# A change to a kernel

A Trainium2 kernel in Tile. Each change is traced through the code before it is run; then its result is given, and at the end why.

## The inputs

From the reference program:

~~~python
D_MODEL = 1024
BATCH = 1
SEQ = 1024
DEPTH = 1
MEM_LEN = 256
D_MIX = D_MODEL
D_SGU = D_MIX // 2
SGU_HEADS = 4
SGU_HEAD_DIM = D_SGU // SGU_HEADS
CHUNK = 128
D_RWKV = D_MIX - D_SGU
RWKV_HEAD_DIM = 64
RWKV_HEADS = D_RWKV // RWKV_HEAD_DIM
DECAY_LORA = 64
ICL_LORA = 64
C_SGU = 3 * D_SGU
C_RWKV = 4 * D_RWKV + DECAY_LORA + ICL_LORA
C_IN = C_SGU + C_RWKV
XATTN_HEADS = 4
XATTN_HEAD_DIM = D_MODEL // XATTN_HEADS
RMS_EPS = 1e-6
LN_EPS = 1e-5
GN_EPS = 64e-5
kernel_name = 'hybrid_sgu_rwkv7_memxattn'
_first_inputs = setup_inputs
~~~

The reference program's inputs, by name, type and shape:

~~~text
x: float32 [1, 1024, 1024]
mem: float32 [1, 256, 1024]
ln_mix_g: float32 [1, 1024]
w_in: float32 [1, 1024, 3712]
sgu_ln_g: float32 [1, 512]
sgu_ln_b: float32 [1, 512]
sgu_ws: float32 [1, 4, 128, 128]
sgu_bs: float32 [1, 4, 128]
sgu_out_g: float32 [1, 512]
rw_mu: float32 [1, 2176]
rw_w0: float32 [1, 512]
rw_w2: float32 [1, 64, 512]
rw_a0: float32 [1, 512]
rw_a2: float32 [1, 64, 512]
rw_k_k: float32 [1, 512]
rw_k_a: float32 [1, 512]
rw_r_k: float32 [1, 8, 64]
rw_gn_g: float32 [1, 512]
rw_gn_b: float32 [1, 512]
w_out: float32 [1, 1024, 1024]
ln_x_g: float32 [1, 1024]
ln_mem_g: float32 [1, 1024]
w_q: float32 [1, 1024, 1024]
w_kv: float32 [1, 1024, 2048]
w_o: float32 [1, 1024, 1024]
ln_f_g: float32 [1024]
~~~

## The kernel

This version passes the check below. Parts that the changes do not touch are left out, as marked.

~~~python
from contextlib import ExitStack, nullcontext
import math
from itertools import chain
import concourse.bass as bass
import concourse.tile as tile
from concourse import mybir
from concourse._compat import with_exitstack
F32 = mybir.dt.float32
F32R = mybir.dt.float32r
AF = mybir.ActivationFunctionType
ALU = mybir.AluOpType
AX = mybir.AxisListType
PSUM = bass.MemoryType.PSUM
DRAM = bass.MemoryType.DRAM
P = 128
T = 1024
KT = 8
HT = 512
C = 64
NC = HT // C
NPAIR = 4
LOGA = math.exp(-0.5)
SHIFT = 19.4
W_RAW = 3
QC = 4
NRA = 3
W_Y1 = (0.0, 0.03)
W_G = (0.01, 0.18)
W_T0 = (0.28, 0.40)
W_Y0 = (0.55, 0.57)
W_T1 = (0.58, 0.68)
W_S = (0.64, 1.0)
W_E = (0.30, 0.98)
W_F = (0.08, 0.36)
W_C = (0.0, 1.0)
N_PROJ = (14, 28, 28)
W_HL = 3
N_KV = (11, 14)
N_AHEAD = 3
N_X = 3
P_RAW = 4
P_HL = 2
LAG = 2
W_KF = (0, 0.858)
W_VF = (0.5, 1.1)
W_TH = (0.454, 0.7)
W_TP = (0.874, 0.894)
W_X0 = (0.072, 1.092)
W_X1 = (0.0, 1.0)
CST = {}
_o = 0
for _n, _w in (("ident", 128), ("blk", 128), ("blk2", 2), ("mask_r", 64), ("mask_a", 64),
               ("m16", 64), ("m32", 64), ("causal", 128), ("ones", 128),
               ("id16", 256), ("rmask", 512)):
    CST[_n] = (_o, _w)
    _o += _w
CST_W = _o
CST_1 = CST["id16"][0]
VEC = {}
# ... lines 60 to 64 left out
VEC_W = _o
@with_exitstack
def tile_hybrid_block(ctx: ExitStack, tc: tile.TileContext, x, xT, mem, memT, cst_d, vec_d, w_sv, w_blk, w2_d, a2_d,
                      wsT_d, bs_d, w_out_d, w_qT_d, w_kv_d, w_o_d, lnf_d, out):
    nc = tc.nc
    const = ctx.enter_context(tc.tile_pool(name="const", bufs=1))
    big = ctx.enter_context(tc.tile_pool(name="big", bufs=1))
    wp = ctx.enter_context(tc.tile_pool(name="wp", bufs=1))
    psA = ctx.enter_context(tc.tile_pool(name="psA", bufs=3, space=PSUM))
    psB = ctx.enter_context(tc.tile_pool(name="psB", bufs=1, space=PSUM))
    psC = ctx.enter_context(tc.tile_pool(name="psC", bufs=1, space=PSUM))
    dram = ctx.enter_context(tc.tile_pool(name="dram", bufs=1, space=DRAM))
    def mm_ps():
        return psA.tile([P, 512], F32, name="mm")
    def co_ps():
        return psB.tile([P, 512], F32, name="co", bufs=2)
    def cb_ps():
        return psB.tile([P, 512], F32, name="cb")
    def ce_ps():
        return psB.tile([P, 512], F32, name="co", bufs=2)
    cst = const.tile([P, CST_1], F32, name="cst")
    vec = const.tile([P, VEC_W], F32, name="vec")
    nc.sync.dma_start(out=vec, in_=vec_d)
    def cs_(n):
        o, w = CST[n]
        return cst[:, o:o + w]
    def vc(n, i):
        o, _ = VEC[n]
        return vec[:, o + i:o + i + 1]
    def vcs(n):
        o, w = VEC[n]
        return vec[:, o:o + w]
    ident = cs_("ident")
    ones = cs_("ones")
    mhalf = const.tile([P, 16], F32, name="mhalf")
    nc.gpsimd.memset(mhalf, -0.5)
    shiftp = const.tile([P, 2], F32, name="shiftp")
    nc.gpsimd.memset(shiftp[:, 0:1], SHIFT)
    nc.gpsimd.memset(shiftp[:, 1:2], -SHIFT)
    warm = const.tile([P, 1], F32, name="warm")
    nc.scalar.activation(out=warm, in_=shiftp[:, 0:1], func=AF.Square)
    der = const.tile([P, 17 + 7 * 4], F32, name="der")
# ... lines 107 to 112 left out
    s_r = const.tile([P, 8], F32, name="s_r")
    mr = const.tile([P, 2], F32, name="mr")
    mbc = const.tile([P, 256], F32, name="mbc")
    y_scr = dram.tile([KT, P, T], F32, name="y_scr")
    kv_scr = dram.tile([16, P, 256], F32, name="kv_scr")
    def rsqrt_small(dst, src, scale, eps, pool):
        n = src.shape[-1] if len(src.shape) == 2 else None
        t = pool.tile([P, 16], F32, name="rs_t")[:, 0:n]
        nc.vector.tensor_scalar(out=t, in0=src, scalar1=scale, scalar2=eps, op0=ALU.mult, op1=ALU.add)
        nc.gpsimd.tensor_tensor(out=dst, in0=t, in1=mhalf[:, 0:n], op=ALU.pow)
    def split(hi, lo, src, eng=None):
        nc.scalar.copy(out=hi, in_=src)
        (eng or nc.vector).tensor_tensor(out=lo, in0=src, in1=hi.bitcast(F32), op=ALU.subtract)
    def fetch(src, shape):
        raw = wp.tile(shape, F32, name="w_raw", bufs=W_RAW)
        nc.sync.dma_start(out=raw, in_=src)
        return raw
    def halves(raw, shape, eng=None):
        hi = wp.tile(shape, F32R, name="w_hi", bufs=W_HL)
        lo = wp.tile(shape, F32R, name="w_lo", bufs=W_HL)
        split(hi, lo, raw, eng)
        return hi, lo
    def load_split(src, shape, eng=None):
        return halves(fetch(src, shape), shape, eng)
    def load_blk(src, eng=None):
        return [load_split(src[:, 4 * g:4 * g + 4, :], [P, 4, P], eng) for g in range(2)]
    def mm3(ps, lh, ll, rh, rl, first, last):
        nc.tensor.matmul(ps, lh, rh, start=first, stop=False)
        nc.tensor.matmul(ps, lh, rl, start=False, stop=False)
        nc.tensor.matmul(ps, ll, rh, start=False, stop=last)
    def col_sum(st, i, src):
        for j in range(2):
            nc.tensor.matmul(st[64 * j:64 * j + 64, 2 * i:2 * i + 2], src[:, 64 * j:64 * j + 64], ones[:, 0:2],
                             start=True, stop=True)
    def col_rstd(r, st, n, scale, eps, pool):
        rsqrt_small(r, st[:, 0:2 * n:2], scale, eps, pool)
    def bcast_cols(r, n, ps, pool):
        bc = pool.tile([P, 4, P], F32, name="st_bc")
        nc.scalar.copy(out=bc[:, 0:n, :], in_=r.unsqueeze(2).broadcast_to([P, n, P]))
        for i in range(n):
            nc.tensor.transpose(out=ps[:, i * P:(i + 1) * P], in_=bc[:, i, :], identity=ident)
    xh = [big.tile([P, T], F32R, name=f"xh{k}", tag=f"big0{k}") for k in range(KT)]
    xl = [big.tile([P, T], F32R, name=f"xl{k}", tag=f"big1{k}") for k in range(KT)]
    def weave(streams):
        order = sorted((lo + (hi - lo) * (i + 0.5) / max(n, 1), j)
                       for j, (g, n, lo, hi) in enumerate(streams) for i in range(n))
        for _, j in order:
            next(streams[j][0], None)
    def drain(g):
        for _ in g:
            pass
    sgv = ctx.enter_context(ExitStack())
    sv_p = sgv.enter_context(tc.tile_pool(name="sgv", bufs=1))
    vh = sv_p.tile([P, KT, 512], F32R, name="vh")
    vl = sv_p.tile([P, KT, 512], F32R, name="vl")
    vn = sv_p.tile([P, 8, 512], F32, name="vn")
    def v_tile(i):
        ps = mm_ps()
# ... lines 171 to 175 left out
        vg = sv_p.tile([P, 512], F32, name="vg", bufs=2)
        nc.scalar.activation(out=vg, in_=ps, func=AF.Gelu)
        st = sv_p.tile([P, 6], F32, name="bst", bufs=2)
        mv = sv_p.tile([P, 2], F32, name="bmv", bufs=2)
        nc.vector.bn_stats(out=st, in_=vg)
        nc.vector.bn_aggr(out=mv, in_=st)
        rs = sv_p.tile([P, 1], F32, name="brs", bufs=2)
# ... lines 183 to 186 left out
    with tc.tile_pool(name="pre", bufs=1) as pre:
        mh = pre.tile([P, KT, 256], F32R, name="mh")
        ml = pre.tile([P, KT, 256], F32R, name="ml")
        def p_fetch(b, g):
            if g == 0:
                return fetch(w_kv_d[b][:, 0:4, :], [P, 4, P])
            raw = pre.tile([P, 4, P], F32, name="p_raw", bufs=P_RAW)
            nc.sync.dma_start(out=raw, in_=w_kv_d[b][:, 4:8, :])
            return raw
        def p_halves(raw, g):
            if g == 0:
                return halves(raw, [P, 4, P])
            hi = pre.tile([P, 4, P], F32R, name="p_hi", bufs=P_HL)
            lo = pre.tile([P, 4, P], F32R, name="p_lo", bufs=P_HL)
            split(hi, lo, raw)
            return hi, lo
        xr = [[None] * 4, [None] * 4]
        def x_load(h, k2):
            xr[h][k2] = t = pre.tile([P, 2, HT], F32, name=f"xr{h}{k2}", tag=f"xr{k2}")
            nc.sync.dma_start(out=t, in_=xT[:, 2 * k2:2 * k2 + 2, h * HT:(h + 1) * HT])
        mraw = [pre.tile([P, 4, 256], F32, name=f"mraw{g}", tag=f"xr{2 + g}") for g in range(2)]
        raws = []
        for g in range(2):
            for i in range(2):
                nc.sync.dma_start(out=mraw[g][:, 2 * i:2 * i + 2, :], in_=memT[:, 4 * g + 2 * i:4 * g + 2 * i + 2, :])
                if i == 0:
                    raw = wp.tile([P, 4, P], F32, name="w_raw", bufs=W_RAW)
# ... lines 214 to 216 left out
        for kk in range(KT):
# ... lines 218 to 221 left out
            if kk % 4 == 0:
                kv0s.append(halves(raws[kk // 4], [P, 4, P]))
        def kv_gen(b, hl=None):
            ps = mm_ps()
            for g in range(2):
# ... lines 227 to 248 left out
        def kv_evac(b):
            ps = pend[b]
            pend[b] = kv = pre.tile([P, 256], F32, name="kv", bufs=3)
            nc.scalar.copy(out=kv, in_=ps[:, 0:256])
        def kv_store(b):
            nc.sync.dma_start(out=kv_scr[b], in_=pend.pop(b))
        def x_half(h):
            ts = slice(h * HT, (h + 1) * HT)
            acc = []
            for k2 in range(4):
                sq = pre.tile([P, 2, HT], F32, name="sq", bufs=3)
# ... lines 260 to 272 left out
            xs = pre.tile([P, 4], F32, name="xs")
# ... lines 274 to 286 left out
        def v_weights():
            for k in range(KT):
                split(vh[:, k, :], vl[:, k, :], fetch(w_sv[:, k, :], [P, 512]))
                yield
# ... lines 291 to 317 left out
    def z_block(b, evac):
        for _ in z_gen(b, evac):
            pass
    with tc.tile_pool(name="sgu", bufs=1) as sg_p:
        mst = sg_p.tile([P, 2], F32, name="mst")
        for i in range(2):
            mt = sg_p.tile([P, T], F32, name="ut", bufs=2)
# ... lines 325 to 334 left out
        wsm = sg_p.tile([P, 4, P], F32, name="wsm")
        nc.sync.dma_start(out=wsm, in_=wsT_d)
        nc.vector.tensor_tensor(out=wsm, in0=wsm, in1=cs_("causal").unsqueeze(1).broadcast_to([P, 4, P]), op=ALU.mult)
        bsb = sg_p.tile([P, 4, P], F32, name="bsb")
        nc.sync.dma_start(out=bsb, in_=bs_d.unsqueeze(0).broadcast_to([P, 4, P]))
        w1 = co_ps()
        nc.tensor.matmul(w1, ones, wsm.rearrange("p h t -> p (h t)"), start=True, stop=True)
# ... lines 342 to 344 left out
        acc = sg_p.tile([P, T], F32, name="acc")
        for j in range(4):
            ut = sg_p.tile([P, T], F32, name="ut", bufs=2)
            q = sg_p.tile([P, T], F32, name="q", bufs=2)
            sg = sg_p.tile([P, T], F32, name="sg", bufs=2)
            def u_evac(h, ps, ut=ut):
                nc.scalar.activation(out=ut[:, h * HT:(h + 1) * HT], in_=ps, func=AF.Gelu)
            def g_evac(h, ps, sg=sg):
                th = sg_p.tile([P, HT], F32, name="gth", bufs=2)
                nc.scalar.activation(out=th, in_=ps, func=AF.Tanh, scale=0.5)
                nc.vector.scalar_tensor_tensor(out=sg[:, h * HT:(h + 1) * HT], in0=th, scalar=1.0, in1=ps,
                                               op0=ALU.add, op1=ALU.mult)
            z_block(j, u_evac)
            z_block(4 + j, g_evac)
            for h in range(2):
                ts = slice(h * HT, (h + 1) * HT)
                sv = co_ps()
                for c in range(4):
# ... lines 363 to 365 left out
                nc.vector.scalar_tensor_tensor(out=qq.rearrange("p (c t) -> p c t", c=4),
                                               in0=sv.rearrange("p (c t) -> p c t", c=4), scalar=vc("s_lng", j),
                                               in1=bsb[:, j, :].unsqueeze(1).broadcast_to([P, 4, P]),
                                               op0=ALU.mult, op1=ALU.add)
                nc.vector.tensor_tensor(out=qq, in0=qq, in1=ut[:, ts], op=ALU.mult)
                if j == 0:
                    nc.scalar.activation(out=acc[:, ts], in_=qq, func=AF.Square)
                else:
                    sq = sg_p.tile([P, HT], F32, name="ssq", bufs=2)
# ... lines 375 to 378 left out
            nc.sync.dma_start(out=y_scr[j], in_=q)
        st = co_ps()
        for i in range(8):
            col_sum(st, i, acc[:, i * P:(i + 1) * P])
        col_rstd(s_r, st, 8, 1.0 / 512, 1e-6, sg_p)
    sgv.close()
    with tc.tile_pool(name="rw", bufs=1) as rw:
        cst2 = rw.tile([P, CST_W - CST_1], F32, name="cst2")
        nc.sync.dma_start(out=cst2, in_=cst_d[:, CST_1:CST_W])
        id16 = cst2[0:64, 0:256].rearrange("p (a b) -> p a b", a=16)
        rmask = cst2[:, 256:768]
        st_d = [rw.tile([P, P], F32, name=f"stdiag{i}") for i in range(2)]
        ab_d = [rw.tile([P, P], F32, name=f"abdiag{i}") for i in range(2)]
        for t in st_d + ab_d:
            nc.gpsimd.memset(t, 0.0)
        nt_scr = [dram.tile([2, 2, QC, C + 1, C], F32, name=f"nt_scr{i}") for i in range(2)]
        t_img = [dram.tile([2, 2, QC, C + 1, C], F32, name=f"t_img{i}") for i in range(2)]
        zero = rw.tile([P, 520], F32, name="zero", tag="E")
        nc.gpsimd.memset(zero, 0.0)
        for d in t_img:
            nc.sync.dma_start(out=bass.AP(tensor=d.tensor, offset=d.offset, ap=[[520, P], [1, 520]]), in_=zero)
        def diag(d):
            return bass.AP(tensor=d.tensor, offset=d.offset, ap=[[16 * C + 16, 64], [C, 16], [1, 16]])
        whi = [rw.tile([P, 512], F32R, name=f"whi{i}") for i in range(2)]
        wlo = [rw.tile([P, 512], F32R, name=f"wlo{i}") for i in range(2)]
        for i, wd in enumerate((w2_d, a2_d)):
            raw = rw.tile([P, 512], F32, name="lraw", tag="th1")
            nc.sync.dma_start(out=raw[0:64], in_=wd)
            nc.sync.dma_start(out=raw[64:128], in_=wd)
            nc.scalar.copy(out=whi[i], in_=raw)
            rows = slice(64 * i, 64 * i + 64)
            nc.gpsimd.memset(wlo[i][64 - 64 * i:128 - 64 * i].bitcast(F32), 0.0)
            nc.vector.tensor_tensor(out=wlo[i][rows], in0=raw[rows], in1=whi[i][rows].bitcast(F32), op=ALU.subtract)
        carry = {}
        def shift_evac(b, h, ps, dst):
            t1 = rw.tile([P, HT + 1], F32, name="t1")
            if h == 0:
                nc.gpsimd.memset(t1[:, 0:1], 0.0)
            else:
                nc.gpsimd.tensor_copy(out=t1[:, 0:1], in_=carry[b])
            nc.scalar.activation(out=t1[:, 1:HT + 1], in_=ps, func=AF.Copy, scale=vc("mu", b))
            if h == 0:
                carry[b] = rw.tile([P, 1], F32, name="carry", bufs=2)
                nc.gpsimd.tensor_copy(out=carry[b], in_=t1[:, HT:HT + 1])
            nc.vector.scalar_tensor_tensor(out=dst, in0=ps, scalar=d_mu[:, b:b + 1], in1=t1[:, 0:HT],
                                           op0=ALU.mult, op1=ALU.add)
        def gate(dst):
            th = rw.tile([P, HT], F32, name="gth", tag="t1")
            nc.scalar.activation(out=th, in_=dst, func=AF.Tanh, scale=0.5)
            nc.vector.scalar_tensor_tensor(out=dst, in0=th, scalar=1.0, in1=dst, op0=ALU.add, op1=ALU.mult)
        halves_u = [dict(p=i // 2, h=i % 2) for i in range(2 * NPAIR)]
        quarters = [dict(u=halves_u[i // 2]) for i in range(4 * NPAIR)]
        def z_evac(p, w):
            def ev(h, ps):
                u = halves_u[2 * p + h]
                u["rkvg"[w]] = dst = rw.tile([P, HT], F32, name="z" + "rkvg"[w], bufs=(5, 2, 3, 3)[w])
                shift_evac(1 + 4 * p + w, h, ps, dst)
                if w == 3:
                    gate(dst)
            return ev
        def z_stream(blocks, then):
            num = lambda pw: 9 + 4 * pw[0] + pw[1]
            nxt = load_blk(w_blk[num(blocks[0])])
            for n, pw in enumerate(blocks):
                cur, nxt, raws = nxt, [], []
                for h in range(2):
                    ps = mm_ps()
                    ts = slice(h * HT, (h + 1) * HT)
                    for kk in range(KT):
                        hi, lo = cur[kk // 4]
                        mm3(ps, hi[:, kk % 4, :], lo[:, kk % 4, :], xh[kk][:, ts], xl[kk][:, ts], kk == 0, kk == 7)
                        i = 8 * h + kk
                        if n + 1 < len(blocks):
                            if i in (1, 2):
                                raws.append(fetch(w_blk[num(blocks[n + 1])][:, 4 * i - 4:4 * i, :], [P, 4, P]))
                            if i in (8, 12):
                                nxt.append(halves(raws[len(nxt)], [P, 4, P]))
                        elif i == 12:
                            next(then)
                        if kk < 7:
                            yield
                    z_evac(*pw)(h, ps)
                    yield
        zwa = rw.tile([P, T], F32, name="zwa", tag="bk")
        z_block(8, lambda h, ps: shift_evac(0, h, ps, zwa[:, h * HT:(h + 1) * HT]))
        lstk = []
        for i in range(2):
            f = rw.tile([64, T], F32, name="lf", tag="ra", bufs=NRA)
            stk = rw.tile([P, T], F32R, name=f"lstk{i}")
            if i == 0:
                nc.scalar.activation(out=f, in_=zwa[0:64], func=AF.Tanh)
            else:
                nc.scalar.copy(out=f, in_=zwa[64:128])
            rh, rl = slice(64 * i, 64 * i + 64), slice(64 - 64 * i, 128 - 64 * i)
            nc.scalar.copy(out=stk[rh], in_=f)
            src = zwa[64:128] if i else f
            nc.vector.tensor_tensor(out=stk[rl], in0=src, in1=stk[rh].bitcast(F32), op=ALU.subtract)
            lstk.append(stk)
        c3 = lambda t: t.rearrange("p (c t) -> p c t", t=C)
        flat = lambda t: t.rearrange("p c t -> p (c t)")
        R = (slice(0, 64), slice(64, 128))
        state = {"i": 0}
        def elementwise(u):
            p, h = u["p"], u["h"]
            r, k = u["r"], u["k"]
            ts = slice(h * HT, (h + 1) * HT)
            pc = slice(p * P, (p + 1) * P)
            if h == 0:
                rkb = rw.tile([P, P], F32, name="rkb")
                nc.vector.tensor_scalar(out=rkb, in0=cs_("blk"), scalar1=vc("r_k", p), scalar2=0.5,
                                        op0=ALU.mult, op1=ALU.mult)
                state["rkb"] = rkb
            th = []
            for i in range(2):
# ... lines 493 to 495 left out
                t = rw.tile([P, HT], F32, name=f"th{i}")
                nc.scalar.activation(out=t, in_=ps, func=AF.Tanh, scale=0.5, bias=(d_w0, d_a0)[i][:, p:p + 1])
                th.append(t)
            thw, tha = th
            yield
            nc.vector.tensor_scalar(out=thw, in0=thw, scalar1=0.5, scalar2=0.5, op0=ALU.mult, op1=ALU.add)
            cs = rw.tile([P, HT], F32, name="cs")
            nc.vector.tensor_tensor_scan(out=cs, data0=rmask, data1=thw, initial=0.0, op0=ALU.mult, op1=ALU.add)
            kk = rw.tile([P, HT], F32, name="kk")
            nc.scalar.activation(out=kk, in_=k, func=AF.Copy, scale=vc("k_k", p))
            sq = thw
            nc.scalar.activation(out=sq, in_=kk, func=AF.Square)
            yield
            E = rw.tile([P, NC, C + 1], F32, name="E")
            nc.gpsimd.memset(E[:, :, 0:1], math.exp(SHIFT))
            nc.scalar.activation(out=E[:, :, 1:C + 1], in_=c3(cs), func=AF.Exp, scale=-LOGA, bias=shiftp[:, 0:1])
            dc = rw.tile([P, NC], F32, name="dc", bufs=3)
# ... lines 513 to 516 left out
            for i in range(4):
                for j in range(2):
                    nc.tensor.matmul(n2[R[j], 2 * i:2 * i + 2], sq[:, i * P + C * j:i * P + C * j + C], cs_("blk2"),
                                     start=True, stop=True)
            dn = rw.tile([P, 8], F32, name="dn")
            nc.vector.tensor_scalar(out=dn, in0=n2[:, 0:8], scalar1=1e-24, scalar2=-2.0, op0=ALU.max, op1=ALU.mult)
            nc.vector.reciprocal(out=dn, in_=dn)
            yield
            ra = rw.tile([P, NC, 2, C], F32, name="ra", bufs=NRA)
            nc.vector.tensor_tensor(out=ra[:, :, 0, :], in0=c3(r), in1=E[:, :, 1:C + 1], op=ALU.mult)
            nc.vector.tensor_tensor(out=ra[:, :, 1, :], in0=c3(kk), in1=E[:, :, 0:C], op=ALU.mult)
            db = sq
            nc.scalar.copy(out=db.rearrange("p (i c) -> p i c", i=8), in_=dn.unsqueeze(2).broadcast_to([P, 8, 64]))
            dps = ce_ps()
            for i in range(4):
                nc.tensor.transpose(out=dps[:, i * P:(i + 1) * P], in_=db[:, i * P:(i + 1) * P], identity=ident)
            yield
            nc.vector.scalar_tensor_tensor(out=kk, in0=tha, scalar=1.0, in1=kk, op0=ALU.add, op1=ALU.mult)
            nc.vector.tensor_tensor(out=kk, in0=kk, in1=cs, op=ALU.mult)
            bk = rw.tile([P, NC, 2, C], F32, name="bk")
            nc.vector.tensor_tensor(out=bk[:, :, 0, :], in0=c3(kk), in1=c3(dps), op=ALU.mult)
            yield
            nc.vector.tensor_scalar(out=tha, in0=tha, scalar1=d_ka[:, p:p + 1], scalar2=d_1ka[:, p:p + 1],
# ... lines 540 to 549 left out
        def grams(i):
            u = halves_u[i]
            ra, bk = u["ra"], u["bk"]
            m_r = cs_("mask_r").unsqueeze(1).broadcast_to([P, QC, C])
            m_a = cs_("mask_a").unsqueeze(1).broadcast_to([P, QC, C])
            ns, ti = nt_scr[i % 2], t_img[i % 2]
            for j in range(2):
                gr = rw.tile([P, QC, 2, C], F32, name="gr", bufs=4)
                an = rw.tile([P, QC, C], F32, name="an", bufs=2)
                nt1 = rw.tile([P, QC, C], F32, name="nt1", bufs=2)
                ak1 = rw.tile([P, QC, C], F32, name="ak1", bufs=2)
                pss = [co_ps().rearrange("p (c x t) -> p c x t", c=QC, x=2) for _ in range(2)]
                for c in range(QC):
                    cc = QC * j + c
                    for hh, x in ((0, 0), (1, 1), (0, 1), (1, 0)):
                        nc.tensor.matmul(pss[hh][R[x], c, :, :], bk[R[hh], cc, x, :], ra[R[hh], cc, :, :],
                                         start=True, stop=True)
                for hh in (1, 0):
                    ps = pss[hh]
                    if hh == 0:
                        nc.vector.tensor_tensor(out=an, in0=ps[:, :, 1, :], in1=m_a, op=ALU.mult)
                    else:
                        nc.vector.tensor_tensor(out=nt1[64:128], in0=ps[0:64, :, 1, :], in1=m_a[0:64], op=ALU.mult)
                        nc.vector.tensor_tensor(out=ak1[64:128], in0=ps[64:128, :, 1, :], in1=m_a[64:128], op=ALU.mult)
                    nc.sync.dma_start(out=ns[j, hh, :, 0:C, :].rearrange("c s t -> s c t"), in_=(an, nt1)[hh][R[hh]])
                    nc.vector.tensor_tensor(out=gr[:, :, hh, :], in0=ps[:, :, 0, :], in1=m_r, op=ALU.mult)
                    yield
                quarters[2 * i + j].update(gr=gr, ntl=(an, nt1), akl=(an, ak1))
                if j == 0:
                    L, X = [flat(t)[0:64].rearrange("p (s t) -> p s t", s=16) for t in (ak1, nt1)]
            nc.sync.dma_start(out=L, in_=diag(ns))
            nc.vector.tensor_tensor(out=X, in0=L.rearrange("p s t -> p t s"), in1=id16, op=ALU.add)
            for s in range(1, 15):
                m = 15 - s
                tmp = rw.tile([64, 56], F32, name="xtmp", bufs=2)[:, 0:m * s].rearrange("p (a b) -> p a b", a=m)
                nc.vector.tensor_tensor(out=tmp, in0=L[:, s, s + 1:16].unsqueeze(2).broadcast_to([64, m, s]),
                                        in1=X[:, s, 0:s].unsqueeze(1).broadcast_to([64, m, s]), op=ALU.mult)
                nc.vector.tensor_tensor(out=X[:, s + 1:16, 0:s], in0=X[:, s + 1:16, 0:s], in1=tmp, op=ALU.add)
            nc.sync.dma_start(out=diag(ti), in_=X)
            u["t16"] = t16 = rw.tile([P, NC, C], F32, name="t16")
            for j in range(2):
                for hh in range(2):
                    nc.sync.dma_start(out=t16[R[hh], QC * j:QC * j + QC, :],
                                      in_=ti[j, hh, :, 0:C, :].rearrange("c s t -> s c t"))
            yield
        def turn(n):
            q, u = quarters[n], quarters[n]["u"]
            bk, c0 = u["bk"], QC * (n % 2)
            avt = rw.tile([P, QC, P], F32, name="avt", bufs=3)
            bkt = rw.tile([P, QC, P], F32, name="bkt", bufs=3)
            ps = co_ps().rearrange("p (c x) -> p c x", c=4)
            for i in range(2):
                nc.tensor.transpose(out=ps[:, i, :], in_=u["v"][:, C * c0 + i * P:C * c0 + (i + 1) * P], identity=ident)
            for j in range(2):
                nc.scalar.copy(out=avt[64:128, j::2, :], in_=ps[R[j], 0:2, :])
            yield
            ps = co_ps().rearrange("p (c x) -> p c x", c=QC)
            for c in range(QC):
                nc.tensor.transpose(out=ps[:, c, :], in_=bk[:, c0 + c, :, :], identity=ident)
            nc.scalar.copy(out=bkt, in_=ps)
            q.update(avt=avt, bkt=bkt)
            yield
        def solve(i):
            u, qs = halves_u[i], quarters[2 * i:2 * i + 2]
            t16 = u["t16"]
            of = lambda key, hh, c, rows: qs[c // QC][key][hh][rows, c % QC, :]
            def pair_mm(ps, fl, fr):
                ps = ps.rearrange("p (c t) -> p c t", c=NC)
                for c in range(NC):
                    for hh in range(2):
                        nc.tensor.matmul(ps[R[hh], c, :], fl(hh, c), fr(hh, c), start=True, stop=True)
                return ps
            tt = rw.tile([P, NC, C], F32, name="tt", bufs=2)
            z = rw.tile([P, NC, C], F32, name="zz")
            akv = rw.tile([P, NC, C], F32, name="akv", bufs=2)
            mk = lambda m: cs_(m).unsqueeze(1).broadcast_to([P, NC, C])
            nc.vector.transpose(out=flat(tt), in_=flat(t16))
            ps = pair_mm(cb_ps(), lambda hh, c: of("ntl", hh, c, R[hh]), lambda hh, c: t16[R[hh], c, :])
            nc.vector.tensor_tensor(out=z, in0=ps, in1=mk("m16"), op=ALU.mult)
            yield
            ps = pair_mm(cb_ps(), lambda hh, c: tt[R[hh], c, :], lambda hh, c: z[R[hh], c, :])
            nc.vector.tensor_tensor(out=t16, in0=t16, in1=ps, op=ALU.add)
            nc.vector.transpose(out=flat(tt), in_=flat(t16))
            yield
            ps = pair_mm(cb_ps(), lambda hh, c: of("ntl", hh, c, R[hh]), lambda hh, c: t16[R[hh], c, :])
            pa = pair_mm(co_ps(), lambda hh, c: of("akl", hh, c, R[1]), lambda hh, c: qs[c // QC]["avt"][R[1], c % QC, R[hh]])
            nc.vector.tensor_tensor(out=z, in0=ps, in1=mk("m32"), op=ALU.mult)
            nc.scalar.copy(out=akv, in_=pa)
            yield
            ps = pair_mm(cb_ps(), lambda hh, c: z[R[hh], c, :], lambda hh, c: tt[R[hh], c, :])
            nc.vector.tensor_tensor(out=tt, in0=tt, in1=ps, op=ALU.add)
            u.update(tt=tt, akv=akv)
            yield
        def serial(i):
            u = halves_u[i]
            ra, dc, tt, akv = u["ra"], u["dc"], u["tt"], u["akv"]
            u["y"] = ytok = rw.tile([P, 4, P], F32, name="ytok", bufs=2)
            for c in range(NC):
                q = quarters[2 * i + c // QC]
                avt, bkt, cq = q["avt"], q["bkt"], c % QC
                first = i % 2 == 0 and c == 0
                last = i % 2 == 1 and c == NC - 1
                n = state["i"]
                state["i"] += 1
                dcc = dc[:, c:c + 1]
                s_old, s_new, ab = st_d[n % 2], st_d[(n + 1) % 2], ab_d[n % 2]
                us = psC.tile([P, 3, P], F32, name="us")
                yc = ytok[R[c % 2], c // 2, :]
                if first:
                    nc.gpsimd.memset(yc, 0.0)
                    for hh in range(2):
                        nc.vector.tensor_copy(out=ab[R[hh], R[hh]], in_=akv[R[hh], c, :])
                else:
                    nc.tensor.matmul(us[:, 0, :], ra[:, c, :, :], s_old, start=True, stop=True)
                    for hh in range(2):
                        nc.vector.tensor_tensor(out=ab[R[hh], R[hh]], in0=us[R[1], 0, R[hh]], in1=akv[R[hh], c, :],
                                                op=ALU.add)
                    nc.scalar.copy(out=yc, in_=us[R[0], 0, :])
                    if not last:
                        sd = rw.tile([P, P], F32, name="sd")
                        nc.scalar.activation(out=sd, in_=s_old, func=AF.Copy, scale=dcc)
                yield
                nc.tensor.matmul(us[:, 1, :], tt[:, c - c % 2:c - c % 2 + 2, :], ab, start=True, stop=True)
                nc.scalar.copy(out=avt[R[0], cq, :], in_=us[R[c % 2], 1, :])
                yield
                if not last:
                    nc.tensor.matmul(us[:, 2, :], bkt[:, cq, :], avt[:, cq, :], start=True, stop=True)
                    for h2 in R:
                        if first:
                            nc.vector.tensor_scalar(out=s_new[h2, h2], in0=us[h2, 2, h2], scalar1=dcc[h2],
                                                    scalar2=None, op0=ALU.mult)
                        else:
                            nc.vector.scalar_tensor_tensor(out=s_new[h2, h2], in0=us[h2, 2, h2], scalar=dcc[h2],
                                                           in1=sd[h2, h2], op0=ALU.mult, op1=ALU.add)
                yield
        def outputs(n):
            q, u = quarters[n], quarters[n]["u"]
            gr, avt = q["gr"], q["avt"]
            yps = psC.tile([P, 512], F32, name="yps")
            for c in range(QC):
                for hh in range(2):
                    o = P * (c // 2) + 64 * hh
                    nc.tensor.matmul(yps[R[c % 2], o:o + 64], gr[:, c, hh, :], avt[:, c, R[hh]], start=True, stop=True)
            yt = u["y"][:, 2 * (n % 2):2 * (n % 2) + 2, :]
            nc.vector.tensor_tensor(out=yt, in0=yt, in1=yps[:, 0:256].rearrange("p (c v) -> p c v", c=2), op=ALU.add)
            yield
        def finish(u):
            p, h, ytok = u["p"], u["h"], u["y"]
            ts = slice(h * HT, (h + 1) * HT)
            y8 = ytok.rearrange("p i (h v) -> p (i h) v", h=2)
            sm = rw.tile([P, 8], F32, name="gsm")
            nc.vector.tensor_reduce(out=sm, in_=y8, axis=AX.X, op=ALU.add)
            nc.vector.scalar_tensor_tensor(out=y8, in0=sm.unsqueeze(2).broadcast_to([P, 8, C]), scalar=-1.0 / C, in1=y8,
                                           op0=ALU.mult, op1=ALU.add)
            ysq = rw.tile([P, 8, C], F32, name="ysq")
            nc.scalar.activation(out=ysq, in_=y8, func=AF.Square)
            sv = rw.tile([P, 8], F32, name="gsv")
            nc.vector.tensor_reduce(out=sv, in_=ysq, axis=AX.X, op=ALU.add)
            rs = rw.tile([P, 8], F32, name="grs")
            rsqrt_small(rs, sv, 1.0 / C, 64e-5, rw)
            yield
            nc.vector.tensor_tensor(out=y8, in0=y8, in1=rs.unsqueeze(2).broadcast_to([P, 8, C]), op=ALU.mult)
            yield
            ps = psC.tile([P, 512], F32, name="yps")
            for i in range(4):
                nc.tensor.transpose(out=ps[:, i * P:(i + 1) * P], in_=ytok[:, i, :], identity=ident)
            yc = ysq.rearrange("p a b -> p (a b)")
            nc.scalar.activation(out=yc, in_=ps, func=AF.Identity, scale=d_gg[:, p:p + 1], bias=d_gb[:, p:p + 1])
            nc.vector.tensor_tensor(out=yc, in0=yc, in1=u["r"], op=ALU.add)
            nc.vector.tensor_tensor(out=yc, in0=yc, in1=u["g"], op=ALU.mult)
            nc.sync.dma_start(out=y_scr[4 + p][:, ts], in_=yc)
            done.add(2 * p + h)
            yield
# ... lines 723 to 725 left out
        def wo_part(j, k):
            g, nh = j // 2, j % 2
            wos[j, k] = wo = big.tile([P, 2, 512], F32R, name="wo", tag=f"big1{4 * nh + k}")
            split(wo[:, 0, :], wo[:, 1, :], fetch(w_out_d[:, 4 * g + k, nh * 512:nh * 512 + 512], [P, 512]))
        def out_proj(steps, ahead):
            def y_load(g, i):
                assert g == 0 or i // 4 + 6 in done
                ts = slice(i * P, (i + 1) * P)
                return load_split(y_scr[4 * g:4 * g + 4, :, ts].rearrange("k p t -> p k t"), [P, 4, P])
            if not h_all:
                for k in range(4):
                    wo_part(0, k)
            nxt = y_load(steps[0][0], steps[0][2])
            if not h_all:
                yield
                h_all.extend(big.tile([P, T], F32, name="h_all", tag=f"big0{i}") for i in range(8))
            for n, (g, nh, i) in enumerate(steps):
                j = 2 * g + nh
                ns = slice(nh * 512, nh * 512 + 512)
# ... lines 745 to 747 left out
                yh, yl = nxt
                if n + 1 < len(steps):
                    nxt = y_load(steps[n + 1][0], steps[n + 1][2])
                ps = mm_ps()
                for k in range(4):
# ... lines 753 to 755 left out
                if g == 0:
                    nc.vector.scalar_tensor_tensor(out=hv, in0=ps, scalar=s_r[:, i:i + 1], in1=hv,
                                                   op0=ALU.mult, op1=ALU.add)
                else:
                    nc.vector.tensor_tensor(out=hv, in0=hv, in1=ps, op=ALU.add)
                if (g, nh, i) in ahead:
# ... lines 762 to 769 left out
        proj = out_proj(steps_0, ahead)
        blocks = [(0, 2), (1, 0), (1, 1), (1, 2), (0, 3), (2, 0), (2, 1), (2, 2), (1, 3), (3, 0), (3, 1), (3, 2), (2, 3), (3, 3)]
        dense = chain(z_stream(blocks, proj), proj)
        NH = 2 * NPAIR
        none = iter(())
        n_dense = {-2: 16, 5: 16 + N_PROJ[0], 6: N_PROJ[1], 7: N_PROJ[2]}
        with tc.manual_schedule(engines={mybir.EngineType.PE}):
            for n in range(-2, NH):
                ok = lambda m: 0 <= m < NH
                streams = [(outputs(2 * n - 1) if ok(n - 1) else none, 1, *W_Y1),
                           (grams(n + 1) if ok(n + 1) else none, 5, *W_G),
                           (serial(n) if ok(n) else none, 3 * NC, *W_C),
                           (turn(2 * n + 2) if ok(n + 1) else none, 2, *W_T0),
                           (outputs(2 * n) if ok(n) else none, 1, *W_Y0),
                           (turn(2 * n + 3) if ok(n + 1) else none, 2, *W_T1),
                           (elementwise(halves_u[n + 2]) if ok(n + 2) else none, 7, *W_E),
                           (solve(n + 1) if ok(n + 1) else none, 4, *W_S),
                           (finish(halves_u[n - 1]) if ok(n - 1) else none, 3, *W_F)]
                weave(streams + [(dense, n_dense.get(n, 32), 0.0, 1.0)])
                for st in streams:
                    drain(st[0])
            weave([(outputs(2 * NH - 1), 1, 0.0, 0.0), (finish(halves_u[-1]), 3, 0.1, 0.5), (dense, 8, 0.0, 1.0)])
        drain(dense)
    with tc.tile_pool(name="tail", bufs=1) as tl:
        kp_h = tl.tile([P, KT, T], F32R, name="kp_h")
        kp_l = tl.tile([P, KT, T], F32R, name="kp_l")
        ktt = [tl.tile([P, 2, 4, 256], F32R, name=f"ktt{i}", tag=f"vp{3 - i}") for i in range(2)]
        def k_fold():
            for hp in range(2):
                kth, ktl = ktt[hp][:, 0], ktt[hp][:, 1]
                for j in range(2):
                    raw = fetch(kv_scr[4 * hp + 2 * j:4 * hp + 2 * j + 2].rearrange("b p m -> p b m"), [P, 2, 256])
                    nc.vector.tensor_tensor(out=raw, in0=raw, in1=mbc.unsqueeze(1).broadcast_to([P, 2, 256]), op=ALU.mult)
                    split(kth[:, 2 * j:2 * j + 2, :], ktl[:, 2 * j:2 * j + 2, :], raw)
                for dt in range(KT):
                    if dt % 2 == 0:
                        raw = tl.tile([P, 2, 4, P], F32, name="pr", bufs=3)
                        nc.sync.dma_start(out=raw, in_=w_qT_d[dt:dt + 2, :, 4 * hp:4 * hp + 4, :].rearrange("a p k c -> p a k c"))
                    hi = tl.tile([P, 4, P], F32R, name="p_hi", bufs=2)
                    lo = tl.tile([P, 4, P], F32R, name="p_lo", bufs=2)
                    split(hi, lo, raw[:, dt % 2])
                    ps = mm_ps()
                    for hh in range(2):
                        for k in range(2):
                            kk = 2 * hh + k
                            mm3(ps[:, 256 * hh:256 * hh + 256], hi[:, kk, :], lo[:, kk, :], kth[:, kk, :], ktl[:, kk, :],
                                k == 0, k == 1)
                            if kk == 1:
                                yield
                    ds = slice(512 * hp, 512 * hp + 512)
# ... lines 820 to 822 left out
                    yield
        weave([(out_proj(steps_1, ahead), 32, 0.0, 1.0), (k_fold(), 32, *W_KF)])
        lnf = tl.tile([P, T], F32, name="lnf", bufs=1)
        nc.sync.dma_start(out=lnf, in_=lnf_d.broadcast_to([P, T]))
        vp_h = [tl.tile([P, 2, T], F32R, name=f"vp_h{i}", tag=f"vp{i}") for i in range(4)]
        vp_l = [big.tile([P, T], F32R, name=f"vp_l{k}", tag=f"big1{k}") for k in range(KT)]
        def v_fold():
            for hd in range(4):
                vth = tl.tile([P, 2, 256], F32R, name="vth", tag="p_hi", bufs=2)
                vtl = tl.tile([P, 2, 256], F32R, name="vtl", tag="p_lo", bufs=2)
# ... lines 833 to 848 left out
        def row_rstd(src, junk, name):
            ss = tl.tile([P, 1], F32, name=name + "s", bufs=2)
            nc.scalar.activation(out=junk, in_=src, func=AF.Square, accum_out=ss)
            rs = tl.tile([P, 1], F32, name=name + "r", bufs=2)
            rsqrt_small(rs, ss, 1.0 / 1024, 1e-6, tl)
            return rs
        def transpose_split(src, pool, nh, nl, res):
            for g in range(2):
                ps = (co_ps, cb_ps)[g]()
                for k in range(4):
                    nc.tensor.transpose(out=ps[:, k * P:(k + 1) * P], in_=src[:, (4 * g + k) * P:(4 * g + k + 1) * P],
                                        identity=ident)
                hi = pool.tile([P, 512], F32R, name=nh, bufs=W_HL if pool is wp else 2)
                lo = pool.tile([P, 512], F32R, name=nl, bufs=W_HL if pool is wp else 2)
                split(hi, lo, ps, nc.vector)
                res += [(hi[:, k * P:(k + 1) * P], lo[:, k * P:(k + 1) * P]) for k in range(4)]
                yield
        def scores(i):
            hv = h_all[i]
            pr = tl.tile([P, T], F32, name="pr", bufs=3)
            rs = row_rstd(hv, pr, "h")
            sc = tl.tile([P, 1], F32, name="sc", bufs=2)
            nc.vector.tensor_scalar(out=sc, in0=rs, scalar1=1.0 / 16, scalar2=None, op0=ALU.mult)
            hT = hTs.pop(i)
            mx = tl.tile([P, 4], F32, name="mx", bufs=2)
            sm = tl.tile([P, 4], F32, name="sm", bufs=2)
# ... lines 875 to 895 left out
        def attend(i):
            hv = h_all[i]
            pT = pTs.pop(i)
            ss = tl.tile([P, 2], F32, name="fs", bufs=2)
            for nb in range(2):
# ... lines 901 to 907 left out
                junk = psC.tile([P, 512], F32, name="yps")
# ... lines 909 to 914 left out
            rs2 = tl.tile([P, 1], F32, name="fr", bufs=2)
# ... lines 916 to 925 left out
        def turn_h(i):
            hTs[i] = []
            return transpose_split(h_all[i], wp, "w_hi", "w_lo", hTs[i])
        def turn_p(i):
            pTs[i] = []
            return transpose_split(prs.pop(i), tl, "p_hi", "p_lo", pTs[i])
        def lead():
            for i in range(LAG):
                yield from turn_h(i)
                yield from scores(i)
# ... lines 936 to 947 left out
    def put(n, a):
        o, w = CST[n]
        c[:, o:o + w] = a
# ... lines 951 to 965 left out
def kernel(**inputs):
# ... lines 967 to 972 left out
    def kmaj(w):
        return cont(w.reshape(-1, P, w.shape[1]).transpose(1, 0, 2))
    def blocks(w):
        n = w.shape[1] // P
        return cont(w.reshape(-1, P, n, P).transpose(2, 1, 0, 3))
# ... lines 978 to 989 left out
    def put(n, v):
        o, w = VEC[n]
        vec[:, o:o + w] = v
# ... lines 993 to 1018 left out
    for n, v in ins.items():
        arrays[f"in_{n}"] = v
        args.append(nc.dram_tensor(f"in_{n}", v.shape, mybir.dt.from_np(v.dtype), kind="ExternalInput").ap())
    args.append(nc.dram_tensor("out_0", (T, T), F32, kind="ExternalOutput").ap())
# ... lines 1023 to 1027 left out
~~~

## The check

Each version is built for the chip and then run in the instruction-level simulator with its race detector on. The run must end, and the outputs must be finite and agree with the reference within bounds. A version can fail by a data race, a semaphore race, a deadlock, NaN or inf, wrong values, a read of memory that it has not written, or a refusal by the build. The simulator fills memory that was never written with NaN and refuses most reads of bytes that still belong to an earlier tile. Tile gives a tile its slot at its first write; tiles of one tag take their slots in the order in which the code first writes them, while other ready work may be reordered; a deadlock over slots is found when the kernel is built.

## Change 1, to the kernel above

~~~diff
--- before.py
+++ after.py
@@ -24,15 +24,23 @@
 W_RAW = 3
 QC = 4
 NRA = 3
-W_Y1 = (0.0, 0.03)
-W_G = (0.01, 0.18)
+W_Y1 = (0.0, 0.02)
+W_G = (0.0, 0.13)
 W_T0 = (0.28, 0.40)
-W_Y0 = (0.55, 0.57)
-W_T1 = (0.58, 0.68)
-W_S = (0.64, 1.0)
+W_Y0 = (0.56, 0.58)
+W_T1 = (0.60, 0.70)
+W_S = (0.72, 1.0)
 W_E = (0.30, 0.98)
 W_F = (0.08, 0.36)
-W_C = (0.0, 1.0)
+D_BIG = 0.685
+D_STEP = 0.235
+D_HOP = (1.45, 1.1, 1.5)
+D_G = (1.55, 0, 1.55, 0, 0)
+D_T = (0.23, 0.46)
+D_E = (1.0, 0, 0.8, 0.46, 0, 0, 0.87)
+D_Y = (0.85,)
+D_S = (1.3, 1.3, 2.2, 1.3)
+D_F = (0, 0, 0.46)
 N_PROJ = (14, 28, 28)
 W_HL = 3
 N_KV = (11, 14)
@@ -389,7 +397,8 @@
         rmask = cst2[:, 256:768]
         st_d = [rw.tile([P, P], F32, name=f"stdiag{i}") for i in range(2)]
         ab_d = [rw.tile([P, P], F32, name=f"abdiag{i}") for i in range(2)]
-        for t in st_d + ab_d:
+        z_buf = [rw.tile([P, NC, C], F32, name=f"zz{i}") for i in range(2)]
+        for t in st_d + ab_d + z_buf:
             nc.gpsimd.memset(t, 0.0)
         nt_scr = [dram.tile([2, 2, QC, C + 1, C], F32, name=f"nt_scr{i}") for i in range(2)]
         t_img = [dram.tile([2, 2, QC, C + 1, C], F32, name=f"t_img{i}") for i in range(2)]
@@ -501,7 +510,7 @@
             nc.vector.tensor_scalar(out=thw, in0=thw, scalar1=0.5, scalar2=0.5, op0=ALU.mult, op1=ALU.add)
             cs = rw.tile([P, HT], F32, name="cs")
             nc.vector.tensor_tensor_scan(out=cs, data0=rmask, data1=thw, initial=0.0, op0=ALU.mult, op1=ALU.add)
-            kk = rw.tile([P, HT], F32, name="kk")
+            kk = rw.tile([P, HT], F32, name="kk", tag="kk")
             nc.scalar.activation(out=kk, in_=k, func=AF.Copy, scale=vc("k_k", p))
             sq = thw
             nc.scalar.activation(out=sq, in_=kk, func=AF.Square)
@@ -620,24 +629,26 @@
                         nc.tensor.matmul(ps[R[hh], c, :], fl(hh, c), fr(hh, c), start=True, stop=True)
                 return ps
             tt = rw.tile([P, NC, C], F32, name="tt", bufs=2)
-            z = rw.tile([P, NC, C], F32, name="zz")
+            z1, z2 = z_buf
+            odd = lambda t: t.rearrange("p c (b k) -> p c b k", b=2)[:, :, :, 0:16]
             akv = rw.tile([P, NC, C], F32, name="akv", bufs=2)
-            mk = lambda m: cs_(m).unsqueeze(1).broadcast_to([P, NC, C])
+            mk = lambda m, w: cs_(m)[:, 0:w].unsqueeze(1).broadcast_to([P, NC, w])
             nc.vector.transpose(out=flat(tt), in_=flat(t16))
             ps = pair_mm(cb_ps(), lambda hh, c: of("ntl", hh, c, R[hh]), lambda hh, c: t16[R[hh], c, :])
-            nc.vector.tensor_tensor(out=z, in0=ps, in1=mk("m16"), op=ALU.mult)
-            yield
-            ps = pair_mm(cb_ps(), lambda hh, c: tt[R[hh], c, :], lambda hh, c: z[R[hh], c, :])
-            nc.vector.tensor_tensor(out=t16, in0=t16, in1=ps, op=ALU.add)
+            m16 = cs_("m16").rearrange("p (b k) -> p b k", b=2)[:, :, 0:16].unsqueeze(1).broadcast_to([P, NC, 2, 16])
+            nc.vector.tensor_tensor(out=odd(z1), in0=odd(ps), in1=m16, op=ALU.mult)
+            yield
+            ps = pair_mm(cb_ps(), lambda hh, c: tt[R[hh], c, :], lambda hh, c: z1[R[hh], c, :])
+            nc.vector.tensor_tensor(out=odd(t16), in0=odd(t16), in1=odd(ps), op=ALU.add)
             nc.vector.transpose(out=flat(tt), in_=flat(t16))
             yield
             ps = pair_mm(cb_ps(), lambda hh, c: of("ntl", hh, c, R[hh]), lambda hh, c: t16[R[hh], c, :])
             pa = pair_mm(co_ps(), lambda hh, c: of("akl", hh, c, R[1]), lambda hh, c: qs[c // QC]["avt"][R[1], c % QC, R[hh]])
-            nc.vector.tensor_tensor(out=z, in0=ps, in1=mk("m32"), op=ALU.mult)
+            nc.vector.tensor_tensor(out=z2[:, :, 0:32], in0=ps[:, :, 0:32], in1=mk("m32", 32), op=ALU.mult)
             nc.scalar.copy(out=akv, in_=pa)
             yield
-            ps = pair_mm(cb_ps(), lambda hh, c: z[R[hh], c, :], lambda hh, c: tt[R[hh], c, :])
-            nc.vector.tensor_tensor(out=tt, in0=tt, in1=ps, op=ALU.add)
+            ps = pair_mm(cb_ps(), lambda hh, c: z2[R[hh], c, :], lambda hh, c: tt[R[hh], c, :])
+            nc.vector.tensor_tensor(out=tt[:, :, 32:64], in0=tt[:, :, 32:64], in1=ps[:, :, 32:64], op=ALU.add)
             u.update(tt=tt, akv=akv)
             yield
         def serial(i):
@@ -664,13 +675,14 @@
                     for hh in range(2):
                         nc.vector.tensor_tensor(out=ab[R[hh], R[hh]], in0=us[R[1], 0, R[hh]], in1=akv[R[hh], c, :],
                                                 op=ALU.add)
-                    nc.scalar.copy(out=yc, in_=us[R[0], 0, :])
                     if not last:
                         sd = rw.tile([P, P], F32, name="sd")
                         nc.scalar.activation(out=sd, in_=s_old, func=AF.Copy, scale=dcc)
                 yield
                 nc.tensor.matmul(us[:, 1, :], tt[:, c - c % 2:c - c % 2 + 2, :], ab, start=True, stop=True)
                 nc.scalar.copy(out=avt[R[0], cq, :], in_=us[R[c % 2], 1, :])
+                if not first:
+                    nc.scalar.copy(out=yc, in_=us[R[0], 0, :])
                 yield
                 if not last:
                     nc.tensor.matmul(us[:, 2, :], bkt[:, cq, :], avt[:, cq, :], start=True, stop=True)
@@ -701,7 +713,7 @@
             nc.vector.tensor_reduce(out=sm, in_=y8, axis=AX.X, op=ALU.add)
             nc.vector.scalar_tensor_tensor(out=y8, in0=sm.unsqueeze(2).broadcast_to([P, 8, C]), scalar=-1.0 / C, in1=y8,
                                            op0=ALU.mult, op1=ALU.add)
-            ysq = rw.tile([P, 8, C], F32, name="ysq")
+            ysq = rw.tile([P, 8, C], F32, name="ysq", tag="kk")
             nc.scalar.activation(out=ysq, in_=y8, func=AF.Square)
             sv = rw.tile([P, 8], F32, name="gsv")
             nc.vector.tensor_reduce(out=sv, in_=ysq, axis=AX.X, op=ALU.add)
@@ -773,21 +785,47 @@
         NH = 2 * NPAIR
         none = iter(())
         n_dense = {-2: 16, 5: 16 + N_PROJ[0], 6: N_PROJ[1], 7: N_PROJ[2]}
+        def drive(steps, n_steps, others, n_big):
+            total = n_big * D_BIG + n_steps * D_STEP + sum(sum(d) for _, d, _, _ in others)
+            due = sorted(((lo + (hi - lo) * (i + 0.5) / len(d)) * total, j, c)
+                         for j, (_, d, lo, hi) in enumerate(others) for i, c in enumerate(d))
+            pace = 0.97 * total / (max(n_steps, 1) / 3 * (sum(D_HOP) + 3 * D_STEP))
+            t = ready = goal = 0.0
+            k = 0
+            while k < n_steps or due or n_big:
+                if k < n_steps and t >= ready:
+                    next(steps, None)
+                    t += D_STEP
+                    goal += pace * (D_HOP[k % 3] + D_STEP)
+                    ready = max(goal, t + D_HOP[k % 3])
+                    k += 1
+                elif due and due[0][0] <= t:
+                    _, j, c = due.pop(0)
+                    next(others[j][0], None)
+                    t += c
+                elif n_big:
+                    next(dense, None)
+                    n_big -= 1
+                    t += D_BIG
+                else:
+                    t = min(([ready] if k < n_steps else []) + [d[0] for d in due[:1]])
         with tc.manual_schedule(engines={mybir.EngineType.PE}):
             for n in range(-2, NH):
                 ok = lambda m: 0 <= m < NH
-                streams = [(outputs(2 * n - 1) if ok(n - 1) else none, 1, *W_Y1),
-                           (grams(n + 1) if ok(n + 1) else none, 5, *W_G),
-                           (serial(n) if ok(n) else none, 3 * NC, *W_C),
-                           (turn(2 * n + 2) if ok(n + 1) else none, 2, *W_T0),
-                           (outputs(2 * n) if ok(n) else none, 1, *W_Y0),
-                           (turn(2 * n + 3) if ok(n + 1) else none, 2, *W_T1),
-                           (elementwise(halves_u[n + 2]) if ok(n + 2) else none, 7, *W_E),
-                           (solve(n + 1) if ok(n + 1) else none, 4, *W_S),
-                           (finish(halves_u[n - 1]) if ok(n - 1) else none, 3, *W_F)]
-                weave(streams + [(dense, n_dense.get(n, 32), 0.0, 1.0)])
-                for st in streams:
-                    drain(st[0])
+                others = [(g(), d, *w) for on, g, d, w in (
+                    (ok(n - 1), lambda: outputs(2 * n - 1), D_Y, W_Y1),
+                    (ok(n + 1), lambda: grams(n + 1), D_G, W_G),
+                    (ok(n + 1), lambda: turn(2 * n + 2), D_T, W_T0),
+                    (ok(n), lambda: outputs(2 * n), D_Y, W_Y0),
+                    (ok(n + 1), lambda: turn(2 * n + 3), D_T, W_T1),
+                    (ok(n + 2), lambda: elementwise(halves_u[n + 2]), D_E, W_E),
+                    (ok(n + 1), lambda: solve(n + 1), D_S, W_S),
+                    (ok(n - 1), lambda: finish(halves_u[n - 1]), D_F, W_F)) if on]
+                steps = serial(n) if ok(n) else none
+                drive(steps, 3 * NC if ok(n) else 0, others, n_dense.get(n, 32))
+                for g, *_ in others:
+                    drain(g)
+                drain(steps)
             weave([(outputs(2 * NH - 1), 1, 0.0, 0.0), (finish(halves_u[-1]), 3, 0.1, 0.5), (dense, 8, 0.0, 1.0)])
         drain(dense)
     with tc.tile_pool(name="tail", bufs=1) as tl:
~~~

### Trace

1. The diff, hunk by hunk.
 - Constants: windows `W_Y1`, `W_G`, `W_Y0`, `W_T1`, `W_S` move. `W_C` goes. Cost tables `D_*` arrive.
 - `z_buf`: two [128, 8, 64] tiles, `zz0` and `zz1`, zeroed once on GpSimd. They replace `zz`.
 - `kk` gets an explicit tag "kk".
 - `solve`: `z1` and `z2` are written only in part, and the updates of `t16` and `tt` cover sub-ranges. PSUM tags `cb` and `co` are used as before.
 - `serial`: the copy of `us[R[0], 0, :]` into `yc` moves from the first step of a chunk to its second.
 - `finish`: `ysq` moves to tag "kk", one slot.
 - `drive` replaces `weave` in the main loop. It sets the code order of every stream.

2. Space. `zz` was 8*64*4 = 2048 bytes per partition. `zz0` and `zz1` are 4096, and `ysq` gives up its own 2048. The pool's net growth is 0 bytes.

3. Partial `z1`. `odd(t)` splits 64 columns into two blocks of 32 and keeps 0..15 and 32..47. The PSUM operand, the mask and the output all have shape [128, 8, 2, 16], with one PSUM input on VectorE, which the Trainium skill's PSUM page allows. Does the matmul `fr = z1[R[hh], c, :]` read unwritten columns 16..31 and 48..63? No: `for t in st_d + ab_d + z_buf: nc.gpsimd.memset(t, 0.0)` wrote them, and later solves write only the same odd ranges. Columns of the product outside `odd` are sums over zeros, so leaving `t16` alone there loses nothing, provided `m16` is zero outside those columns. The mask contents are in left-out lines.

4. `z2[:, :, 0:32]` is the stationary operand, with columns 32..63 zero by the memset. The product goes to `tt[:, :, 32:64]` alone. The left half would receive z2 rows multiplied by `tt[k, 0:32]`. If `m32` keeps rows k of 32 and above, these are the lower-left block of `tt`, zero because the `t_img` zeros surround the 16-wide diagonal blocks and the first update stays within a 32 block. That mask too is left out. Nothing printed contradicts it.

5. Shared tag "kk". Can `kk` and `ysq` be live together? `finish` has due points at 0.08 + 0.28*(i+0.5)/3: 0.127, 0.22, 0.313. `elementwise` first writes `kk` in its second step, due at 0.30 + 0.68*1.5/7 = 0.446. `due` is sorted and popped from the front, so the last `ysq` access precedes the first `kk` write. `drain(g)` ends `elementwise` before the next iteration's `finish`. The last uses of `kk` fall in the same generator. No crossing appears in the printed order.

6. `bk` has one slot. `turn(2n+3)` reads the old one at 0.625 and 0.675. `elementwise` writes the new one in its fifth step at 0.30 + 0.68*4.5/7 = 0.737. The order holds. `solve` starts at 0.755, after both turns.

7. Moved `yc` copy. The matmul into `us[:, 1, :]` now precedes the read of `us[R[0], 0, :]`. Both lie in one bank. `start=True` clears written-bits over the bank but not data, as the Trainium skill's PSUM page states, so part 0 survives. The read and the writes are ordered by Tile's same-bank tracking. The copy reads a tile still held. It now sits next to the `avt` copy on ScalarE, with distinct outputs. What must hold is that `outputs` comes after the second step of each chunk it uses, for both `avt[R[0], cq, :]` and `yc`.

8. So where does `drive` put `outputs(2n)`? It needs chunks 0..3 through `k = 3*3 + 1 = 10`. Its due point is (0.56 + 0.02*0.5) = 0.57 of `total`. Before step 10, `ready = max(goal, t + D_HOP[k % 3])` forces at least three chunks of 1.45+1.1+1.5 plus one hop of 1.45, 13.6 in all, and ten steps of 0.235: 15.95.

9. A middle trip, n = 2. `total` = 32*0.685 + 24*0.235 + 15.87 = 43.43, so the due point is 24.76. `pace` is 0.97*43.43/38.04 = 1.107. With only dense items between hops, a chunk takes 3+2+3 items of 0.685 plus 0.705, which is 6.185. Step 10 then comes near 20.8, before 24.76. That trip looks safe.

10. The last trip, n = 7. `ok(8)` and `ok(9)` are false, so only `outputs(13)`, `outputs(14)` and `finish(6)` are in `others`, with costs 0.85 + 0.85 + 0.46. `n_dense[7]` is 28. `total` = 19.18 + 5.64 + 2.16 = 26.98. The due point of `outputs(14)` is 15.379, below the 15.95 floor of step 10. `pace` is 0.688, but `t + D_HOP` still holds the steps apart.

11. The loop by hand for n = 7. Step 0 ends at 0.235, ready 1.685. One dense item gives 0.92. `outputs(13)` (due 0.27) gives 1.77. Step 1 ends at 2.005, ready 3.105. Two dense items give 3.375. Step 2 ends at 3.61, ready 5.11. A zero-cost `finish` step and three dense items give 5.665. Step 3 ends at 5.90, ready 7.35. Dense, `finish` at cost 0, two dense: 7.955. Step 4 ends at 8.19, ready 9.29. Dense 8.875, `finish` at 0.46: 9.335. Step 5 ends at 9.57, ready 11.07. Three dense: 11.625. Step 6 ends at 11.86, ready 13.31. Three dense: 13.915. Step 7 ends at 14.15, ready 15.25. Two dense: 15.52. Step 8 ends at 15.755, ready 17.255. Now `due[0][0] <= t` holds with 15.379, and `outputs(14)` runs.

12. What is written then? Steps 0..8 complete chunks 0, 1 and 2. Chunk 3 has not started. `outputs(14)` issues `nc.tensor.matmul(yps[...], gr[:, c, hh, :], avt[:, c, R[hh]], ...)` for c = 3, reading all 128 partitions of `avt[:, 3, :]`. `turn` wrote only `avt[64:128, j::2, :]`. The sole writer of rows 0..63 is `nc.scalar.copy(out=avt[R[0], cq, :], ...)` in step 10, later in the code. Could a dependency rescue this? No: a write that follows a read in code becomes write-after-read, so the read stays first. The slot is one of three used in rotation by earlier quarters, so those bytes belong to an earlier `avt`.

13. The next instruction has the same fault: `yt` covers `ytok[:, 0:2, :]`, and `ytok[64:128, 1, :]` is chunk 3's `yc`, also unwritten. The later `yc` copy would overwrite the sum besides, which would be wrong values if anything ran that far.

14. Other trips, briefly. n = 6 has `total` 19.18 + 5.64 + 12.74 = 37.56 and due point 21.41, against a dense-only estimate near 20.8. The margin is thin and not needed for the verdict. For n = -2 and -1, `n_steps` is 0, `max(n_steps, 1)` avoids division by zero, and the loop ends.

15. Weighing. The partial masks, the shared tag and the moved PSUM read close on printed lines, apart from mask contents. The fault in steps 11 and 12 is fixed by constants and occurs on every schedule. The expected first failure is the read of `avt` rows 0..63, chunk 3, in `outputs(14)`: bytes this tile has not written and an earlier tile left. Wrong values would only follow it.

Verdict before the run: it reads memory that it has not written, or goes out of bounds (chance of passing: 4 in 100).

### Result

The version read memory that it had not written, or went out of bounds.

~~~text
RuntimeError: Attempt to read data for sbuf tensor avt_6386 (id: 939) accessed memory that's potentially conflicting with
  - avt_5369 (line 607, id: 793)
~~~

## Trying a fix

Steps 11 and 12 found this fault. `avt_6386` is the tile read for c = 3 in `outputs(14)`; `avt_5369`, written at line 607 in `turn`, is the earlier tile whose bytes remain. `drive` must hold the item until chunk 3's serial steps are issued.

~~~diff
--- before.py
+++ after.py
@@ -787,7 +787,7 @@
         n_dense = {-2: 16, 5: 16 + N_PROJ[0], 6: N_PROJ[1], 7: N_PROJ[2]}
         def drive(steps, n_steps, others, n_big):
-            total = n_big * D_BIG + n_steps * D_STEP + sum(sum(d) for _, d, _, _ in others)
-            due = sorted(((lo + (hi - lo) * (i + 0.5) / len(d)) * total, j, c)
-                         for j, (_, d, lo, hi) in enumerate(others) for i, c in enumerate(d))
+            total = n_big * D_BIG + n_steps * D_STEP + sum(sum(d) for _, d, *_ in others)
+            due = sorted(((lo + (hi - lo) * (i + 0.5) / len(d)) * total, j, c, sum(need))
+                         for j, (_, d, lo, hi, *need) in enumerate(others) for i, c in enumerate(d))
             pace = 0.97 * total / (max(n_steps, 1) / 3 * (sum(D_HOP) + 3 * D_STEP))
             t = ready = goal = 0.0
@@ -800,6 +800,6 @@
                     ready = max(goal, t + D_HOP[k % 3])
                     k += 1
-                elif due and due[0][0] <= t:
-                    _, j, c = due.pop(0)
+                elif due and due[0][0] <= t and k >= due[0][3]:
+                    _, j, c, _ = due.pop(0)
                     next(others[j][0], None)
                     t += c
@@ -809,5 +809,5 @@
                     t += D_BIG
                 else:
-                    t = min(([ready] if k < n_steps else []) + [d[0] for d in due[:1]])
+                    t = min(([ready] if k < n_steps else []) + [d[0] for d in due[:1] if d[0] > t])
         with tc.manual_schedule(engines={mybir.EngineType.PE}):
             for n in range(-2, NH):
@@ -817,5 +817,5 @@
                     (ok(n + 1), lambda: grams(n + 1), D_G, W_G),
                     (ok(n + 1), lambda: turn(2 * n + 2), D_T, W_T0),
-                    (ok(n), lambda: outputs(2 * n), D_Y, W_Y0),
+                    (ok(n), lambda: outputs(2 * n), D_Y, (*W_Y0, 3 * QC)),
                     (ok(n + 1), lambda: turn(2 * n + 3), D_T, W_T1),
                     (ok(n + 2), lambda: elementwise(halves_u[n + 2]), D_E, W_E),
~~~

`outputs(2 * n)` now waits for 12 serial steps, which cover chunks 0 to 3 and their last reads of `avt`. Items behind it keep their order, so `turn(2 * n + 3)` also stays behind it in the code and cannot ask for that quarter's slot ahead of `outputs(2 * n)`. The filter in `min` stops time moving back to a held item, so the loop ends. No bytes are added. Remaining risks are left-out mask contents and dense items running slightly ahead in a held trip. Chance of passing: 86 in 100.

The patched version passed the check.

The run confirms that holding `outputs(2 * n)` back ends the fault in the simulator; the patched version was not run on a chip. It cures the order itself; it rewrites a few lines of `drive` and one entry of `others`, and keeps the rest of the change. The count of 12 waits one step longer than the sum needs, since step 10 writes the last rows. "written at line 607" is false: by the diff's numbering that line is `avt = rw.tile(...)`, which creates the tile. The message names neither `outputs(14)` nor c = 3; both come from the count in steps 11 and 12. The hold of `turn(2 * n + 3)` and the `d[0] > t` filter were not tested alone.

## Why change 1 failed

The rule comes from the code: a generator that reads a tile must be stepped after the steps of the other generator that fill it, because Tile orders accesses by their place in the code. `weave` kept this by position, with step 10 at 10.5/24 = 0.4375 of a trip and `outputs` at 0.56. `drive` compared only a time that shrinks with `total` against hops that do not.

A chip would be harmed: the matmul would take stale rows, and the later `yc` copy would overwrite part of the sum (not run).

The trace in hindsight. Steps 10 to 12 decided it. Recounted, one detail is false: step 6 has `turn(2n+3)` read the old `bk` at 0.625 and 0.675, but its first step transposes `u["v"]` and only the second, at 0.675, reads `bk`; the order found there still holds. The message confirms step 12's claim that the bytes belong to an earlier `avt`. Step 14's thin margin for n = 6 resolves by recount as safe: step 10 starts at about 19.8, before 21.41. The `m16` and `m32` masks in steps 3 and 4 rested on left-out lines; the patched version keeps both edits and passed, which settles them for the simulator. Step 13's `yc` fault has the same cause and is gone behind the gate.

To carry over. When fixed positions give way to a cost-driven order of generators, check that each consumer is issued after its last producer step, first in the trips with the smallest total. A consumer that is issued before the earliest possible time of that step proves a fault, but a later one does not prove safety: either count the actual order or gate the consumer on the producer's step count.
